# A change to a kernel

A Trainium2 kernel in Tile. Each change is traced through the code before it is run; then its result is given, and at the end why.

## The inputs

From the reference program:

~~~python
D_MODEL = 1024
BATCH = 1
SEQ = 128
DEPTH = 2
DEC_BATCH = 1
DEC_SEQ = 256
PAST_LEN = 128
GRID_W = 64
ROPE_THETA = 10000.0
EPS = 1e-6
Q_BLOCK = 128
N_MOD = 9
D_FF = 2816
DA_HEADS = 6
DA_QK = 32
DA_V = 2 * DA_QK
DA_WIDTH = DA_HEADS * DA_V
MLA_HEADS = 6
MLA_Q_RANK = 256
MLA_KV_RANK = 128
MLA_NOPE = 64
MLA_ROPE = 32
MLA_V = 64
MLA_WIDTH = MLA_HEADS * MLA_V
S5_WIDTH = D_MODEL - DA_WIDTH - MLA_WIDTH
S5_CH = 16
S5_GROUPS = S5_WIDTH // S5_CH
S5_STATE = 64
MIX_WIDTH = DA_WIDTH + MLA_WIDTH + S5_WIDTH
IN_SIZES = (DA_HEADS * 2 * DA_QK, DA_HEADS * 2 * DA_QK, DA_WIDTH, MLA_Q_RANK, MLA_KV_RANK, MLA_ROPE, S5_WIDTH)
IN_COLS = 3 * DA_WIDTH + MLA_Q_RANK + MLA_KV_RANK + MLA_ROPE + S5_WIDTH
kernel_name = 'hybrid_dit_diffattn_mla_s5_step'
F32 = jnp.float32
~~~

The reference program's inputs, by name, type and shape:

~~~text
x_prompt: float32 [1, 128, 1024]
x_sample: float32 [1, 256, 1024]
cache_diff_k: float32 [1, 2, 128, 6, 64]
cache_diff_v: float32 [1, 2, 128, 6, 64]
cache_mla_ckv: float32 [1, 2, 128, 128]
cache_mla_kpe: float32 [1, 2, 128, 32]
state_s5_re: float32 [1, 2, 2, 16, 64]
state_s5_im: float32 [1, 2, 2, 16, 64]
c: float32 [1, 1024]
c_ctx: float32 [1024]
w_ada: float32 [2, 1024, 9216]
b_ada: float32 [2, 9216]
norm_w: float32 [2, 3, 1024]
ffn_w_in: float32 [2, 2, 1024, 5632]
ffn_w_out: float32 [2, 2, 2816, 1024]
w_in: float32 [2, 1024, 1824]
diff_lambda: float32 [2, 4, 32]
diff_subln_w: float32 [2, 64]
mla_q_norm_w: float32 [2, 256]
mla_w_q_up: float32 [2, 256, 576]
mla_kv_norm_w: float32 [2, 128]
mla_w_kv_up: float32 [2, 128, 768]
s5_a_re: float32 [2, 2, 16, 64]
s5_a_im: float32 [2, 2, 16, 64]
s5_log_step: float32 [2, 2, 16]
s5_b_re: float32 [2, 2, 16, 64, 16]
s5_b_im: float32 [2, 2, 16, 64, 16]
s5_c_re: float32 [2, 2, 16, 16, 64]
s5_c_im: float32 [2, 2, 16, 16, 64]
s5_d: float32 [2, 16, 16]
s5_w_glu: float32 [2, 256, 256]
s5_b_glu: float32 [2, 256]
w_out: float32 [2, 1024, 1024]
final_norm_w: float32 [1024]
~~~

## The kernel

This version passes the check below. Parts that the changes do not touch are left out, as marked.

~~~python
import math
from contextlib import ExitStack
import numpy as np
import concourse.bass as bass
import concourse.tile as tile
from concourse import mybir
from concourse._compat import with_exitstack
F32 = mybir.dt.float32
FR = mybir.dt.float32r
I32 = mybir.dt.int32
AF = mybir.ActivationFunctionType
ALU = mybir.AluOpType
AX = mybir.AxisListType
D = 1024
NS = 256
NP = 128
NT = NS + NP
DEPTH = 2
NB = D // 128
DFF = 2816
NJ = DFF // 128
QUARTERS = ((0, 6), (6, 6), (12, 5), (17, 5))
HEADS = 6
EPS = 1e-6
GW = 64
NCH = NT // 8
RAWB, SPB = 3, 2
# ... lines 28 to 36 stand in the diff
    out, o = {}, 0
    for name, n in spec:
        out[name] = (o, o + n)
# ... lines 40 to 45 stand in the diff
    d = {}
    x = np.concatenate([a['x_sample'][0], a['x_prompt'][0]], 0)
    d['xT'] = x.reshape(NT, NB, 128).transpose(2, 1, 0).reshape(128, NB * NT)
    w = a['w_ada']
# ... lines 50 to 55 stand in the diff
        s = m.shape[:-1]
        return np.moveaxis(m.reshape(s + (8, 2, 16)), -2, -3).reshape(s + (256,))
    w = a['w_in']
    u = perm_cols(w[..., 1568:1824])
    q, k, v = (w[..., 384 * i:384 * i + 384].reshape(2, D, 3, 128) for i in range(3))
    cols = [u] + [m for b in range(3) for m in (q[:, :, b], k[:, :, b])]
    cols += [v[:, :, 0], v[:, :, 1], v[:, :, 2], w[..., 1408:1536], w[..., 1152:1408], w[..., 1472:1568]]
    w = np.concatenate(cols, -1).reshape(2, 8, 128, 1888)
    wa = w[..., :1792].reshape(2, 8, 128, WIN_PAIRS, 256).transpose(0, 2, 3, 1, 4).reshape(2, 128, 14336)
    wb = w[..., 1792:].transpose(0, 2, 1, 3).reshape(2, 128, 768)
    d['win'] = np.concatenate([wa, wb], -1)
    w = a['w_out']
    wc = np.moveaxis(perm_cols(np.moveaxis(w[:, 768:], 1, -1)), -1, 1)
    w = np.concatenate([w[:, :768], wc], 1)
    d['wout'] = w.reshape(2, 8, 128, 4, 256).transpose(0, 3, 2, 1, 4).reshape(2, 4, 128, 2048)
    qu = a['mla_w_q_up'].reshape(2, 2, 128, 576).transpose(0, 2, 1, 3).reshape(2, 128, 1152)
    kv = a['mla_w_kv_up'].reshape(2, 128, HEADS, 2, 64).transpose(0, 1, 3, 2, 4).reshape(2, 128, 768)
    gl = perm_cols(a['s5_w_glu'])
    gl = perm_cols(gl.transpose(0, 2, 1)).transpose(0, 2, 1)
    gl = gl.reshape(2, 2, 128, 256).transpose(0, 2, 1, 3).reshape(2, 128, 512)
    d['wsm'] = np.concatenate([qu, kv, gl], -1)
    def bmat(m):
        return m.reshape(2, 2, 8, 2, 64, 16).transpose(0, 3, 4, 1, 2, 5).reshape(2, 128, 256)
    def cmat(m):
        return m.reshape(2, 2, 8, 2, 16, 64).transpose(0, 3, 5, 1, 2, 4).reshape(2, 128, 256)
# ... lines 81 to 86 stand in the diff
    small = {
        'a_re': gstate(a['s5_a_re']), 'a_im': gstate(a['s5_a_im']), 'lstep': gstate(np.ascontiguousarray(ls)),
        'h0': h0,
        'b_ada': a['b_ada'].reshape(144, 128).T, 'nw': a['norm_w'].reshape(48, 128).T,
        'fnw': a['final_norm_w'].reshape(8, 128).T, 'qnw': a['mla_q_norm_w'].reshape(4, 128).T,
# ... lines 92 to 97 stand in the diff
    d['lam'] = np.broadcast_to(a['diff_lambda'].reshape(1, 256), (128, 256))
    d['kc'] = a['cache_diff_k'][0].reshape(2, 128, 3, 128).transpose(0, 3, 2, 1).reshape(2, 128, 384)
    d['vc'] = a['cache_diff_v'][0].reshape(2, 128, 384)
    d['ckvc'] = a['cache_mla_ckv'][0].transpose(0, 2, 1)
    d['kpec'] = a['cache_mla_kpe'][0].transpose(0, 2, 1)
    t = np.arange(NS)
    inv = np.float32(10000.0) ** (-np.arange(8, dtype=np.float32) / np.float32(8))
    cs, sn = [], []
    for pos in (t // GW, t % GW):
        ang = pos.astype(np.float32)[:, None] * inv[None, :]
        c, s = np.cos(ang), np.sin(ang)
        cs += [c, c]
# ... lines 110 to 116 stand in the diff
        'ident': np.eye(128, dtype=np.float32), 'cos': cs.reshape(128, 64),
        'sin': sn.reshape(128, 64),
        'mask16': (p[:, None] % 16 == np.arange(16)[None]).astype(np.float32),
        'hsum': (p[:, None] // 64 == np.arange(32)[None]).astype(np.float32) / np.float32(64),
        'hsel': (p[None] // 64 == p[:, None] % 32).astype(np.float32),
        'perm': (p[:, None] == (p[None] ^ 8)).astype(np.float32),
        'cosF': np.concatenate([pc] * 4, 0), 'sinF': np.concatenate([ps] * 4, 0),
    }
    d['const'] = np.concatenate([const[n] for n, _ in _CONST], 1)
    return {k: np.ascontiguousarray(v, dtype=np.float32) for k, v in d.items()}
_OUTS = {'yT': (128, NB * NT), 'ndk': (2, 128, 384), 'ndv': (2, 128, 384), 'nckv': (2, 128, 128),
         'nkpe': (2, 32, 128), 'ns5': (2, 128, 32)}
def _unlayout(o):
    y = o['yT'].reshape(128, NB, NT).transpose(2, 1, 0).reshape(NT, D)
    s5 = o['ns5'].reshape(2, 2, 64, 2, 2, 8).transpose(3, 0, 4, 5, 1, 2).reshape(2, 1, 2, 2, 16, 64)
    c = np.ascontiguousarray
    return (c(y[NS:][None]), c(y[:NS][None]), c(o['ndk'].reshape(2, 128, 3, 128).transpose(0, 3, 2, 1).reshape(1, 2, 128, 6, 64)),
            c(o['ndv'].reshape(1, 2, 128, 6, 64)), c(o['nckv'].transpose(0, 2, 1)[None]),
            c(o['nkpe'].transpose(0, 2, 1)[None]), c(s5[0]), c(s5[1]))
@with_exitstack
def trunk(ctx, tc, I, O):
    nc = tc.nc
    V, S, G, T = nc.vector, nc.scalar, nc.gpsimd, nc.tensor
    cst = ctx.enter_context(tc.tile_pool(name="cst", bufs=1))
    wp = ctx.enter_context(tc.tile_pool(name="wp", bufs=3))
    sp = ctx.enter_context(tc.tile_pool(name="sp", bufs=1))
    dr = ctx.enter_context(tc.tile_pool(name="dr", bufs=2, space=bass.MemoryType.DRAM))
    psp = ctx.enter_context(tc.tile_pool(name="psp", bufs=7, space=bass.MemoryType.PSUM))
# ... lines 145 to 153 stand in the diff
    cosT = co[:, CO['cos'][0]:CO['cos'][1]].rearrange("p (t e) -> p t e", t=2)
    sinT = co[:, CO['sin'][0]:CO['sin'][1]].rearrange("p (t e) -> p t e", t=2)
    perm = co[:, CO['perm'][0]:CO['perm'][1]]
    cosF = co[:, CO['cosF'][0]:CO['cosF'][1]]
    sinF = co[:, CO['sinF'][0]:CO['sinF'][1]]
# ... lines 159 to 165 stand in the diff
    V.memset(lsum[:, 1], 1.0 / 256)
    epst = cst.tile([128, 1], F32, name="epst")
    V.memset(epst, EPS)
    def tt(out, a, b, op, eng=None):
        return (eng or V).tensor_tensor(out, a, b, op=op)
    def mul(out, a, b, eng=None):
        return tt(out, a, b, ALU.mult, eng)
    def add(out, a, b, eng=None):
        return tt(out, a, b, ALU.add, eng)
    def sub(out, a, b, eng=None):
        return tt(out, a, b, ALU.subtract, eng)
    def ts(out, a, s1, s2=None, op0=ALU.mult, op1=ALU.add):
        if s2 is None:
            V.tensor_scalar(out, a, s1, None, op0=op0)
        else:
            V.tensor_scalar(out, a, s1, s2, op0=op0, op1=op1)
    def stt(out, a, s, b, op0, op1):
        V.scalar_tensor_tensor(out, a, s, b, op0=op0, op1=op1)
    def act(out, a, f, **k):
        S.activation(out, a, f, **k)
    def mm3(out, whi, wlo, xhi, xlo, first, last):
        T.matmul(out, whi, xhi, start=first, stop=False)
        T.matmul(out, whi, xlo, start=False, stop=False)
        T.matmul(out, wlo, xhi, start=False, stop=last)
    def load(src, n=2048):
        raw = wp.tile([128, 2048], F32, tag="raw", name="raw", bufs=RAWB)
        nc.sync.dma_start(raw[:, :n], src)
        return raw
    def split(view, k, n):
        hi = wp.tile([128, 1024], FR, tag="whi", name="whi", bufs=SPB)
        lo = wp.tile([128, 1024], FR, tag="wlo", name="wlo", bufs=SPB)
        h = hi[:, :k * n].rearrange("p (k n) -> p k n", k=k)
        l = lo[:, :k * n].rearrange("p (k n) -> p k n", k=k)
# ... lines 199 to 204 stand in the diff
    first_steps = set()
    def fill(n=1):
        for _ in range(n):
            if fillers:
                fillers.pop(0)()
    conds = cst.tile([128, 8, 32], F32, name="conds")
    V.memset(conds, 0.0)
    act(conds[:, :, 0:2], SMV('cond').rearrange("p (k c) -> p k c", c=2), AF.Silu)
    adaT = [cst.tile([128, 72, 2], F32, name=f"adaT{l}") for l in range(DEPTH)]
    bada = SMV('b_ada').rearrange("p (l b) -> p l b", l=2)
    def ada_steps(l, g):
        w = 512 if g < 4 else 256
        units = 8 if g < 4 else 4
        st = {}
        def unit(u):
            raw = load(I['wada'][l, g * 8 + u])
            if u == 0:
                st['ps'] = psp.tile([128, 512], F32, tag="ada", name="adaps", bufs=1)
            ps = st['ps']
            for kk in range(8 // units):
                k = u * (8 // units) + kk
                for q in range(4):
                    c0 = kk * 1024 + q * w
                    T.matmul(ps[32 * q:32 * q + 32, 0:w], conds[:, k, :], raw[:, c0:c0 + w],
                             start=(k == 0), stop=(k == 7))
            if u == units - 1:
                ad = sp.tile([128, 512], F32, tag="ad", name="ad")
                act(ad[:, :w], ps[:, :w], AF.Copy)
                pt = bank("adapt")
                nch = w // 128
                for c in range(nch):
                    T.transpose(pt[:, c * 128:(c + 1) * 128], ad[:, c * 128:(c + 1) * 128], ident)
                b0 = g * 16
                pv = pt[:, 0:nch * 128].rearrange("p (c q x) -> p q c x", c=nch, q=4)[:, :, :, 0:2]
                ov = adaT[l][:, b0:b0 + 4 * nch, :].rearrange("p (q c) x -> p q c x", c=nch)
                bv = bada[:, l, b0:b0 + 4 * nch].rearrange("p (q c) -> p q c", c=nch)
                for q in range(4):
                    add(ov[:, q], pv[:, q], bv[:, q, :, None].broadcast_to([128, nch, 2]))
        return [lambda u=u: unit(u) for u in range(units)]
    def mods(l, i):
        s = cst.tile([128, 8, 2], F32, name=f"mod{l}{i}")
        nw = SMV('nw').rearrange("p (l i k) -> p l i k", l=2, i=3)[:, l, i, :]
        stt(s, adaT[l][:, (3 * i + 1) * 8:(3 * i + 1) * 8 + 8, :], 1.0, nw[:, :, None].broadcast_to([128, 8, 2]),
            ALU.add, ALU.mult)
        return s, adaT[l][:, 3 * i * 8:3 * i * 8 + 8, :]
    def gates(l, i):
        g = adaT[l][:, (3 * i + 2) * 8:(3 * i + 2) * 8 + 8, :]
        if i == 1:
            return g
        h = cst.tile([128, 8, 2], F32, name=f"gate{l}{i}")
        ts(h, g, 0.5)
        return h
    xT = cst.tile([128, NB, NT], F32, name="xTt")
    CR = ((0, 0, NS), (1, NS, NT))
    def new_h():
        return [[sp.tile([128, NT + 2], FR, tag=f"h{x}{k}", name=f"h{x}{k}") for k in range(NB)] for x in "hl"]
    class Norm:
        def __init__(self):
            self.acc = sp.tile([128, NT], F32, tag="acc", name="acc")
        def block(self, k):
            if k == 0:
                act(self.acc, xT[:, 0, :], AF.Square)
            else:
# ... lines 268 to 277 stand in the diff
        act(a, v, AF.Sqrt, bias=epst[:p])
        r = sp.tile([128, n], F32, tag="sq", name="rs_r", bufs=2)[:p]
        V.reciprocal(r, a)
        stt(a, v, EPS, r, ALU.add, ALU.mult)
        stt(a, a, -0.5, r, ALU.mult, ALU.mult)
        out = sp.tile([128, n], F32, tag=tag, name="rs_out", bufs=2)[:p]
        stt(out, a, 1.5, r, ALU.add, ALU.mult)
        return out
    def ffn_h_block(h, s, sh, k):
        hh, hl = h[0][k], h[1][k]
        for c, a, b in CR:
            act(hh[:, a:b], xT[:, k, a:b], AF.Copy, scale=s[:, k, c:c + 1])
            stt(hl[:, a:b], xT[:, k, a:b], s[:, k, c:c + 1], hh[:, a:b], ALU.mult, ALU.subtract)
        G.tensor_copy(hh[:, NT:NT + 2], sh[:, k, :])
        sub(hl[:, NT:NT + 2], sh[:, k, :], hh[:, NT:NT + 2], G)
    def x_update(ps, m2, g):
        for h in range(2):
            m = 2 * m2 + h
            for c, a, b in CR:
                stt(xT[:, m, a:b], ps[h][:, a:b], g[:, m, c:c + 1], xT[:, m, a:b], ALU.mult, ALU.add)
# ... lines 298 to 304 stand in the diff
            hq = {}
            def new_quarter(q):
                hq[q] = (fp.tile([128, 6, NT], FR, tag="hidh", name="hidh", bufs=2),
                         fp.tile([128, 6, NT], FR, tag="hidl", name="hidl", bufs=2))
            st = {}
            def up_post(j, ps):
                q = [n for n, (a, c) in enumerate(QUARTERS) if a <= j < a + c][0]
                if q not in hq:
                    new_quarter(q)
                dh, dl = hq[q]
                jj = j - QUARTERS[q][0]
                if 'R' not in st:
                    st['R'] = norm.rstd()
                R = st['R']
                bb = fp.tile([128, 2, 2], F32, tag="bb", name="bb", bufs=2)
                t = fp.tile([128, 2, NT], F32, tag="t", name="t")
                for z in (1, 0):
                    V.tensor_copy(bb[:, z], ps[z][:, NT:NT + 2])
                    mul(t[:, z], ps[z][:, 0:NT], R)
                sl = fp.tile([128, NT], F32, tag="sl", name="sl", bufs=2)
                for c, a, b in CR:
                    act(sl[:, a:b], t[:, 1, a:b], AF.Silu, bias=bb[:, 1, c:c + 1])
                    stt(sl[:, a:b], t[:, 0, a:b], bb[:, 0, c:c + 1], sl[:, a:b], ALU.add, ALU.mult)
                act(dh[:, jj, :], sl, AF.Copy)
                st['last'] = sub(dl[:, jj, :], sl, dh[:, jj, :])
            def up_weights(j):
                raw = load(I['wfi'][l, i, j]).rearrange("p (k z n) -> p k z n", k=8, z=2)
                return [split(raw[:, :, z, :], 8, 128) for z in range(2)]
            def up(j):
                w = up_weights(j)
                ps = [bank("up"), bank("up")]
# ... lines 336 to 339 left out
                up_post(j, ps)
            def up_first():
                ws = [up_weights(j) for j in range(1)]
                pss = [[bank("up"), bank("up")] for _ in range(1)]
                for k in range(NB):
                    for w, ps in zip(ws, pss):
                        for z in range(2):
                            mm3(ps[z][:, :NT + 2], w[z][0][:, k, :], w[z][1][:, k, :], hh[k], hl[k],
                                k == 0, k == NB - 1)
                for j in range(1):
                    up_post(j, pss[j])
            def down(q, m2):
                j0, n = QUARTERS[q]
                raw = load(I['wfo'][l, i, m2, :, j0 * 256:(j0 + n) * 256], n * 256)
                raw = raw[:, :n * 256].rearrange("p (k z n) -> p k z n", k=n, z=2)
                ps = [bank("down"), bank("down")]
                dh, dl = hq[q]
                for z in range(2):
                    w = split(raw[:, :, z, :], n, 128)
                    for k in range(n):
                        mm3(ps[z][:, :NT], w[0][:, k, :], w[1][:, k, :], dh[:, k, :], dl[:, k, :],
                            k == 0, k == n - 1)
                g = gate()
                x_update(ps, m2, g)
                if q == 3:
                    after(2 * m2)
                    after(2 * m2 + 1)
                fill_after()
            def fill_after():
                if fillers and fillers[0] in first_steps:
                    with tc.issue_after(st['last'].ins):
# ... lines 371 to 378 stand in the diff
            for q in range(4):
                for m2 in range(4):
                    down(q, m2)
                if q + 2 < 4:
                    j0, n = QUARTERS[q + 2]
                    for j in range(j0, j0 + n):
                        up(j)
                        fill_after()
            while any(f in prepset for f in fillers):
                fill_after()
# ... lines 389 to 396 stand in the diff
        ts(xc, x, -87.0, 88.0, ALU.max, ALU.min)
        ts(kf, xc, 1.0 / math.log(2.0), MAGIC, ALU.mult, ALU.add)
        ts(kf, kf, MAGIC, None, ALU.subtract)
        ts(pw, kf, 127.0, 8388608.0, ALU.add, ALU.mult)
        stt(r, kf, -LN2H, xc, ALU.mult, ALU.add)
        stt(r, kf, -LN2L, r, ALU.mult, ALU.add)
        ts(p, r, 1.0 / 5040)
        for f in (720, 120, 24, 6, 2, 1):
            stt(p, p, 1.0 / f, r, ALU.add, ALU.mult)
        stt(out, p, 1.0, pw.bitcast(F32), ALU.add, ALU.mult)
    def vsin(out, th, n, shift):
        kf, r = tmp(n), tmp(n)
        ts(kf, th, 1.0 / (2 * math.pi), 0.25 if shift else 0.0)
        ts(kf, kf, MAGIC, None, ALU.add)
        ts(kf, kf, MAGIC, None, ALU.subtract)
        stt(r, kf, -PI2[0], th, ALU.mult, ALU.add)
        stt(r, kf, -PI2[1], r, ALU.mult, ALU.add)
        stt(r, kf, -PI2[2], r, ALU.mult, ALU.add)
        if shift:
            ts(r, r, math.pi / 2, None, ALU.add)
        ts(r, r, 3.1415925, -3.1415925, ALU.min, ALU.max)
        act(out, r, AF.Sin)
    def cmul(ore, oim, ar, ai, br, bi, m, n=None):
# ... lines 420 to 423 left out
        sub(ore, m[0], m[1])
        add(oim, m[2], m[3])
    lamv = cst.tile([128, 2], F32, name="lamv")
    lbr = cst.tile([128, 32], F32, name="lbr")
    lbi = cst.tile([128, 32], F32, name="lbi")
    cor = cst.tile([128, 32], F32, name="cor")
    coi = cst.tile([128, 32], F32, name="coi")
    zc = cst.tile([128, 32], F32, name="zc")
    zs = cst.tile([128, 32], F32, name="zs")
    r8 = cst.tile([128, 32], F32, name="r8")
    def s5_common():
        lt = sp.tile([128, 256], F32, tag="acc", name="lt")
        nc.scalar.dma_start(lt, I['lam'])
        lv = lt.rearrange("p (l x n) -> p l x n", l=2, x=4)
        pr = sp.tile([128, 2, 2, 32], F32, tag="sq", name="lamp", bufs=2)
        mul(pr, lv[:, :, 0::2, :], lv[:, :, 1::2, :])
        ein = tmp(36)
        V.tensor_reduce(ein[:, 32:36].rearrange("p (l x) -> p l x", l=2), pr, axis=AX.X, op=ALU.add)
        V.tensor_copy(ein[:, 0:32], SMV('lstep'))
        eo = tmp(36)
        vexp(eo, ein, 36)
        le = eo[:, 32:36].rearrange("p (l x) -> p l x", l=2)
        sub(lamv, le[:, :, 0], le[:, :, 1])
        for l in range(2):
            ts(lamv[:, l:l + 1], lamv[:, l:l + 1], 0.8 - 0.6 * math.exp(-0.3 * l), None, ALU.add)
        x, th, e, c, s_ = tmp(32), tmp(32), tmp(32), tmp(32), tmp(32)
        mul(x, SMV('a_re'), eo[:, 0:32])
        mul(th, SMV('a_im'), eo[:, 0:32])
# ... lines 452 to 456 left out
        m = [tmp(32) for _ in range(4)]
# ... lines 458 to 461 left out
        for _ in range(2):
            m = [tmp(32) for _ in range(4)]
            a, b = tmp(32), tmp(32)
# ... lines 465 to 467 left out
        d, n1, d2 = tmp(32), tmp(32), tmp(32)
        mul(d, SMV('a_re'), SMV('a_re'))
        mul(d2, SMV('a_im'), SMV('a_im'))
        add(d, d, d2)
# ... lines 472 to 483 left out
    def s5_prep(l, s5p):
        P = {'pool': s5p}
        c0 = 16 * l
        work = {}
        def powers():
            raw = cur['fp'].tile([128, 512], F32, tag="s5raw", name="s5b")
# ... lines 490 to 502 left out
            h0 = SMV('h0')[:, 32 * l:32 * l + 32].rearrange("p (r g) -> p r g", r=2)
# ... lines 504 to 512 left out
        def bbar():
            raw = work['raw']
# ... lines 515 to 526 left out
        def otab(d, hf):
# ... lines 528 to 534 left out
            sh = [128, 2, 9, 16]
# ... lines 536 to 544 left out
        def gtab(d, hf):
# ... lines 546 to 548 left out
            sh = [128, 2, 8, 16]
# ... lines 550 to 564 left out
        def kext():
            o, bd = P['O'], work['bd']
            pk = bank("kext")
# ... lines 568 to 590 left out
        def etab():
# ... lines 592 to 599 left out
            while n < 16:
# ... lines 601 to 606 left out
                sh = [128, 16, n]
# ... lines 608 to 627 left out
    def mixer(l, h, norm, P, s5stack, after, gate):
        oh, ol = [None], [None]
        with ExitStack() as ctx2:
            mp = ctx2.enter_context(tc.tile_pool(name="mix", bufs=1, reuse_waits="tile"))
# ... lines 632 to 638 left out
            def weights(u):
                n = 256 if u < WIN_PAIRS else 96
                raw = load(I['win'][l, :, 2048 * u:2048 * u + 8 * n], 8 * n)[:, :8 * n]
                raw = raw.rearrange("p (k n) -> p k n", k=8)
# ... lines 643 to 645 left out
            def product(u, outer=False):
                m = 128 if u < WIN_PAIRS else 96
                ws = weights(u)
                pss = [bank("pj") for _ in ws]
# ... lines 650 to 659 left out
                bb = mp.tile([128, 2], F32, tag="bb", name="bb", bufs=3)
# ... lines 661 to 666 left out
            def biased(dst, t, bb, c, p=slice(0, 128)):
                _, a, b = CR[c]
                act(dst, t[p, a:b], AF.Identity, bias=bb[p, c:c + 1])
            def rope_f(dst, src, p=slice(0, 128)):
                ps = bank("rot")
# ... lines 672 to 728 left out
            def s5_scan(d, px):
# ... lines 730 to 741 left out
                h2 = mp.tile([128, 2, 384], F32, tag="t768", name="hst", bufs=4)
                for r in range(2):
                    xv = m[2 * r].rearrange("p (g n) -> p g n", g=8)[:, :, n0]
# ... lines 745 to 762 left out
            def s5_demod(d):
                E = P['E']
                h2 = hst[d]
# ... lines 766 to 781 left out
                    V.tensor_copy(fr[:, :, :, nh], P['h0'][p, :, d * 8:d * 8 + 8])
                    if nz is not None:
                        V.memset(fr[:, :, :, nz], 0.0)
            def norm_blocks(tiles, sums, w, dsts):
                ps = bank("nps")
                for i, grp in enumerate(tiles):
                    for j, t in enumerate(grp):
                        sq = t384("nsq")
# ... lines 790 to 793 left out
                for i, grp in enumerate(tiles):
                    pr = bank("npr")
# ... lines 796 to 846 left out
            ckT = mp.tile([128, 512], F32, tag="ckT", name="ckT")
# ... lines 848 to 887 left out
            kpT = mp.tile([96, 512], F32, tag="kpT", name="kpT")
# ... lines 889 to 896 left out
            ap = ctx2.enter_context(tc.tile_pool(name="att", bufs=1, side="right", reuse_waits="tile"))
            wsm = ap.tile([128, 768], F32, tag="wsm", name="wsm")
            nc.scalar.dma_start(wsm, I['wsm'][l, :, 1152:1920])
            wk, wv = wsm[:, 0:384], wsm[:, 384:768]
# ... lines 901 to 945 left out
            def da_keys(b):
                kbd = ap.tile([128, 4, 512], F32, tag="kbd", name="kbd", bufs=2)
                kbds[b] = kbd
                G.memset(kbd, 0.0)
                for i in range(4):
                    p = slice(32 * i, 32 * i + 32)
                    ts(kbd[p, i, :], kT[p, b, :], DA_SCALE)
# ... lines 953 to 957 left out
            class DA:
                def __init__(self, b, h2, t, wt):
                    self.b, self.h2, self.t, self.wt = b, h2, t, wt
                    self.n, self.k0 = (384, 0) if t < 2 else (128, 384)
                def scores(self):
                    t, n = self.t, self.n
                    scs = []
                    for c in range(2):
                        sc = bank("sc")[:, :n]
                        T.matmul(sc, qT[:, self.b, t * 128:(t + 1) * 128],
                                 kbds[self.b][:, 2 * self.h2 + c, self.k0:self.k0 + n], start=True, stop=True)
                        scs.append(sc)
                    (e0, e1), r = softmax(scs, n)
                    mul(r[:, 1:2], r[:, 1:2], lamv[:, l:l + 1])
                    ts(e1, e1, r[:, 1:2])
                    stt(e0, e0, r[:, 0:1], e1, ALU.mult, ALU.subtract)
                    self.w = e0
                def finish(self):
                    wT, wTp = self.wt[self.h2]
                    t = self.t
                    wtrans(wT[:, :, t * 128:(t + 1) * 128] if t < 2 else wTp, self.w, self.n // 128)
                    if t == 2 and self.h2 == 1:
# ... lines 980 to 992 stand in the diff
                    self.n, self.k0 = (384, 0) if t < 2 else (128, 384)
                def scores(self):
                    t, n = self.t, self.n
                    sc = bank("sc")[:, :n]
                    T.matmul(sc, qT2[:, self.h, t * 128:(t + 1) * 128], kTs[self.h][:, self.k0:self.k0 + n],
                             start=True, stop=True)
                    (e,), r = softmax([sc], n)
                    ts(e, e, r[:, 0:1])
# ... lines 1001 to 1013 left out
            def mla_q(t):
                if not wqb:
                    wqb.append(load(I['wsm'][l, :, 0:1152], 1152)[:, :1152].rearrange("p (k n) -> p k n", k=2))
                wq = wqb[0]
                for z in range(2):
                    pq = bank("pq")
                    for k in range(2):
                        T.matmul(pq[:, 0:288], cT[:, k, t * 128:(t + 1) * 128], wq[:, k, 288 * z:288 * z + 288],
# ... lines 1022 to 1026 left out
            def mla_v(t):
                pt = bank("vt2p")
                T.matmul(pt[:, :384], ckT[:, t * 128:(t + 1) * 128], wv, start=True, stop=True)
                S.copy(vt2[:, t], pt[:, :384])
            def mla_qT(h_):
                pt = bank("qt2p")
                for t in range(3):
                    T.transpose(pt[:96, t * 128:(t + 1) * 128], qt2[:, t, h_ * 96:h_ * 96 + 96], ident)
                act(qT2[:, h_], pt[:96, :NT], AF.Copy, scale=MLA_SCALE)
            seqs = []
            for kind in ('da', 'mla'):
                sq_ = []
                for b in range(3):
                    wt = []
                    for h2 in range(2):
                        for t in range(3):
                            sq_.append((kind, b, h2, t, wt))
                seqs.append(sq_)
            units = []
            da, mla = seqs
            units = da[:6]
            for i in range(12):
                units += [mla[i], da[6 + i]]
            units += mla[12:]
            pre = {}
            early = ([lambda t=t: mla_q(t) for t in range(3)] + [lambda t=t: mla_v(t) for t in range(4)] +
                     [lambda h_=h_: mla_qT(h_) for h_ in range(6)])
# ... lines 1054 to 1063 stand in the diff
            for i in range(-LEAD, len(units) + LOOK):
                for f in pre.get(i + LEAD, []):
                    f()
                if 0 <= i < len(units):
                    kind, b, h2, t, wt = units[i]
                    if t == 0:
                        wt.append(wtiles())
                    objs[i] = DA(b, h2, t, wt) if kind == 'da' else MLA(2 * b + h2, t, wt)
# ... lines 1072 to 1076 left out
            for m2 in range(4):
                raw = load(I['wout'][l, m2]).rearrange("p (k z n) -> p k z n", k=8, z=2)
                ps = [bank("pout"), bank("pout")]
                for z in range(2):
                    w = split(raw[:, :, z, :], 8, 128)
                    for k in (6, 7, 0, 1, 2, 3, 4, 5):
                        mm3(ps[z][:, :NT], w[0][:, k, :], w[1][:, k, :], oh[0][k][:, :NT], ol[0][k][:, :NT],
                            k == 6, k == 5)
                x_update(ps, m2, gate())
                after(2 * m2)
                after(2 * m2 + 1)
                fill()
    def lazily(f):
        box = []
        def get():
            if not box:
# ... lines 1093 to 1102 stand in the diff
        p, steps = s5_prep(l, pool)
        prepset.update(steps)
# ... lines 1105 to 1125 stand in the diff
            if a:
                out.append(a.pop(0))
            if b:
                out.append(b.pop(0))
        return out
    fillers += ada_steps(0, 1) + inter(ada_steps(0, 2), prep)
    def drain(n):
        while len(fillers) > n:
            fill()
    for l in range(DEPTH):
        nx = {}
        def after_last(k):
            if k == 0:
                nx['n'] = Norm()
            nx['n'].block(k)
            act(xT[:, k], xT[:, k], AF.Copy, scale=SMV('fnw')[:, k:k + 1])
        def after_h(l2, i2):
            def f(k):
                if k == 0:
                    nx['n'] = Norm()
                    nx['s'], nx['sh'] = mods(l2, i2)
                    nx['h'] = new_h()
                nx['n'].block(k)
                ffn_h_block(nx['h'], nx['s'], nx['sh'], k)
            return f
# ... lines 1151 to 1157 stand in the diff
                fillers += ada_steps(1, 0) + ada_steps(1, 1) + ada_steps(1, 2)
        else:
            fillers += ada_steps(1, 3) + ada_steps(1, 4)
        mixer(l, nx['h'], nx['n'], P, s5stack, after_h(l, 2), lazily(lambda: gates(l, 1)))
        if not last:
            s5stack, P, prep = open_s5(l + 1)
            fillers += prep
        open_ffn()
        ffn(l, 1, nx['h'], nx['n'], lazily(lambda: gates(l, 2)), after_last if last else after_h(l + 1, 0), 4)
# ... lines 1167 to 1178 stand in the diff
    import concourse.bacc as bacc
    from concourse.bass_utils import run_bass_kernel_spmd
    arrays = _layout(inputs)
    nc = bacc.Bacc("TRN2", target_bir_lowering=False, num_devices=1)
    ins = {n: nc.dram_tensor(f"in_{n}", arrays[n].shape, F32, kind="ExternalInput").ap() for n in _NAMES}
    outs = {n: nc.dram_tensor(f"out_{n}", s, F32, kind="ExternalOutput").ap() for n, s in _OUTS.items()}
    with tile.TileContext(nc, schedule_with_timeline_sim=True) as tc:
        trunk(tc, ins, outs)
    r = run_bass_kernel_spmd(nc, [{f"in_{n}": arrays[n] for n in _NAMES}], core_ids=[0])
    return _unlayout({n: np.asarray(r.results[0][f"out_{n}"]) for n in _OUTS})
~~~

## The check

Each version is built for the chip and then run in the instruction-level simulator with its race detector on. The run must end, and the outputs must be finite and agree with the reference within bounds. A version can fail by a data race, a semaphore race, a deadlock, NaN or inf, wrong values, a read of memory that it has not written, or a refusal by the build. The simulator fills memory that was never written with NaN and refuses most reads of bytes that still belong to an earlier tile. Tile gives a tile its slot at its first write; tiles of one tag take their slots in the order in which the code first writes them, while other ready work may be reordered; a deadlock over slots is found when the kernel is built.

## Change 1, to the kernel above

~~~diff
--- before.py
+++ after.py
@@ -28,9 +28,9 @@
 WIN_PAIRS = 7
 DA_SCALE = 32 ** -0.5
 MLA_SCALE = 96 ** -0.5
-_SMALL = (('a_re', 32), ('a_im', 32), ('lstep', 32), ('h0', 64),
-          ('b_ada', 144), ('nw', 48), ('fnw', 8), ('qnw', 4), ('kvnw', 2), ('subln', 2),
-          ('bglu', 4), ('d', 4), ('cond', 16))
+_SMALL = (('cond', 16), ('sel', 4), ('b_ada', 144), ('nw', 48),
+          ('a_re', 32), ('a_im', 32), ('lstep', 32), ('h0', 64),
+          ('fnw', 8), ('qnw', 4), ('kvnw', 2), ('subln', 2), ('bglu', 4), ('d', 4))
 _CONST = (('ident', 128), ('cos', 64), ('sin', 64), ('mask16', 16), ('hsum', 32), ('hsel', 128),
           ('perm', 128), ('cosF', 256), ('sinF', 256))
 def _offsets(spec):
@@ -40,6 +40,7 @@
         o += n
     return out, o
 SM, NSMALL = _offsets(_SMALL)
+NEARLY = SM['a_re'][0]
 CO, NCONST = _offsets(_CONST)
 def _layout(inp):
     a = {k: np.asarray(v) for k, v in inp.items()}
@@ -50,6 +51,7 @@
     wa = w[:, :, :8192].reshape(2, 8, 128, 4, 2048).transpose(0, 3, 1, 2, 4).reshape(2, 32, 128, 2048)
     wb = w[:, :, 8192:].reshape(2, 4, 2, 128, 1024).transpose(0, 1, 3, 2, 4).reshape(2, 4, 128, 2048)
     d['wada'] = np.concatenate([wa, wb], 1)
+    d['wada'][0, :8] = w[0, :, :2048].reshape(8, 128, 2, 8, 128).transpose(3, 1, 0, 2, 4).reshape(8, 128, 2048)
     d['wfi'] = a['ffn_w_in'].reshape(2, 2, 8, 128, 2, NJ, 128).transpose(0, 1, 5, 3, 2, 4, 6).reshape(2, 2, NJ, 128, 2048)
     d['wfo'] = a['ffn_w_out'].reshape(2, 2, NJ, 128, 4, 256).transpose(0, 1, 4, 3, 2, 5).reshape(2, 2, 4, 128, NJ * 256)
     def perm_cols(m):
@@ -81,6 +83,7 @@
     d['s5'] = np.concatenate([bmat(a['s5_b_re']), bmat(a['s5_b_im']), cmat(a['s5_c_re']), cmat(a['s5_c_im'])], -1)
     def gstate(m):
         return m.reshape(2, 2, 8, 2, 64).transpose(3, 4, 0, 1, 2).reshape(128, 32)
+    p = np.arange(128)
     ls = np.broadcast_to(a['s5_log_step'][..., None], (2, 2, 16, 64))
     h0 = np.stack([gstate(a['state_s5_re'][0]), gstate(a['state_s5_im'][0])], 1)
     h0 = h0.reshape(128, 2, 2, 16).transpose(0, 2, 1, 3).reshape(128, 64)
@@ -92,6 +95,7 @@
         'kvnw': a['mla_kv_norm_w'].T, 'subln': np.concatenate([a['diff_subln_w'].T] * 2, 0),
         'bglu': perm_cols(a['s5_b_glu']).reshape(4, 128).T,
         'd': a['s5_d'].reshape(2, 2, 128).transpose(2, 0, 1).reshape(128, 4),
+        'sel': np.stack([p // 64 * 2 + p % 32 == n for n in range(4)], 1).astype(np.float32),
         'cond': np.stack([a['c'][0], a['c_ctx']], 1).reshape(8, 128, 2).transpose(1, 0, 2).reshape(128, 16),
     }
     d['small'] = np.concatenate([small[n] for n, _ in _SMALL], 1)
@@ -110,7 +114,6 @@
         sn += [-s, s]
     cs = np.concatenate(cs, 1).astype(np.float32).reshape(2, 128, 32).transpose(1, 0, 2)
     sn = np.concatenate(sn, 1).astype(np.float32).reshape(2, 128, 32).transpose(1, 0, 2)
-    p = np.arange(128)
     pc = cs.transpose(1, 0, 2).reshape(NS, 32).T
     ps = sn.transpose(1, 0, 2).reshape(NS, 32).T
     const = {
@@ -145,9 +148,8 @@
     def bank(name):
         return psp.tile([128, 512], F32, tag="P", name=name)
     sm = cst.tile([128, NSMALL], F32, name="sm")
-    nc.scalar.dma_start(sm, I['small'])
+    nc.scalar.dma_start(sm[:, :NEARLY], I['small'][:, :NEARLY])
     co = cst.tile([128, NCONST], F32, name="co")
-    nc.scalar.dma_start(co, I['const'])
     def SMV(n):
         return sm[:, SM[n][0]:SM[n][1]]
     ident = co[:, CO['ident'][0]:CO['ident'][1]]
@@ -159,7 +161,7 @@
     mask16 = co[:, CO['mask16'][0]:CO['mask16'][1]]
     hsum = co[:, CO['hsum'][0]:CO['hsum'][1]]
     hsel = co[:, CO['hsel'][0]:CO['hsel'][1]]
-    ones = cst.tile([128, 128], F32, name="ones")
+    ones = cst.tile([128, 1], F32, name="ones")
     V.memset(ones, 1.0 / D)
     lsum = cst.tile([128, 2, 32], F32, name="lsum")
     V.memset(lsum[:, 0], 1.0 / 128)
@@ -199,6 +201,8 @@
         act(h, view, AF.Copy)
         sub(l, view, h)
         return h, l
+    def tmp(n, dt=F32):
+        return sp.tile([128, n], dt, tag="tiny", name="tiny", bufs=12)
     fillers = []
     cur = {}
     prepset = set()
@@ -268,10 +272,33 @@
                 sq = sp.tile([128, NT], F32, tag="sq", name="sq", bufs=2)
                 act(sq, xT[:, k, :], AF.Square)
                 add(self.acc, self.acc, sq)
-        def rstd(self):
+        def rstd(self, keep=True):
             pm = bank("pm")
-            T.matmul(pm[:, :NT], ones, self.acc, start=True, stop=True)
-            return rsqrt(pm[:, :NT], "R")
+            for t in range(3):
+                T.matmul(pm[:, t:t + 1], self.acc[:, 128 * t:128 * t + 128], ones, start=True, stop=True)
+            r = rsqrt_small(pm[:, 0:3], 3)
+            pr = bank("pr")
+            for t in range(3):
+                T.matmul(pr[:, 128 * t:128 * t + 128], r[:, t:t + 1].broadcast_to([128, 128]), ident,
+                         start=True, stop=True)
+            if not keep:
+                return pr[:, :NT]
+            R = sp.tile([128, NT], F32, tag="R", name="R", bufs=2)
+            act(R, pr[:, :NT], AF.Copy)
+            return R
+    def rsqrt_small(v, n):
+        x, i, y, a = tmp(n), tmp(n, I32), tmp(n, I32), tmp(n)
+        ts(x, v, EPS, None, ALU.add)
+        ts(i, x.bitcast(I32), 1, None, ALU.logical_shift_right)
+        ts(y, i, -1, 0x5f3759df)
+        y = y.bitcast(F32)
+        for _ in range(3):
+            mul(a, x, y)
+            stt(a, a, -0.5, y, ALU.mult, ALU.mult)
+            z = tmp(n)
+            stt(z, a, 1.5, y, ALU.add, ALU.mult)
+            y = z
+        return y
     def rsqrt(v, tag, p=128):
         n = v.shape[-1]
         a = sp.tile([128, n], F32, tag="sq", name="rs_a", bufs=2)[:p]
@@ -298,7 +325,7 @@
     def open_ffn():
         cur['stack'] = ExitStack()
         cur['fp'] = cur['stack'].enter_context(tc.tile_pool(name="ffn", bufs=1, reuse_waits="tile"))
-    def ffn(l, i, h, norm, gate, after, quiet=0):
+    def ffn(l, i, h, norm, gate, after, quiet=0, started=()):
         hh, hl = h
         fp = cur['fp']
         with cur['stack']:
@@ -371,8 +398,11 @@
                         fill()
                 else:
                     fill()
-            up_first()
-            for j in range(1, 12):
+            for j, ps in enumerate(started):
+                up_post(j, ps)
+            if not started:
+                up_first()
+            for j in range(max(1, len(started)), 12):
                 up(j)
                 if j >= quiet:
                     fill_after()
@@ -389,8 +419,6 @@
     MAGIC = 12582912.0
     LN2H, LN2L = 0.693145751953125, 1.42860677e-06
     PI2 = (6.28125, 0.0019350051879882812, 2 * math.pi - 6.28125 - 0.0019350051879882812)
-    def tmp(n, dt=F32):
-        return sp.tile([128, n], dt, tag="tiny", name="tiny", bufs=12)
     def vexp(out, x, n):
         xc, kf, r, p = tmp(n), tmp(n), tmp(n), tmp(n)
         pw = tmp(n, I32)
@@ -980,13 +1008,14 @@
                         po = pv(vtm, self.b, [w[0] for w in self.wt], [w[1] for w in self.wt])
                         V.tensor_copy(oT[:, self.b], po[:, :NT])
             kTs = {}
-            def mla_keys(h_):
+            def mla_keys(b):
                 pk = bank("pk")
-                T.matmul(pk[:64], wk[:, 64 * h_:64 * h_ + 64], ckT, start=True, stop=True)
-                k_ = ap.tile([96, 512], F32, tag="kTh", name="kTh", bufs=3)
-                S.copy(k_[0:64], pk[:64])
-                G.tensor_copy(k_[64:96], kpT[64:96])
-                kTs[h_] = k_
+                T.matmul(pk, wk[:, 128 * b:128 * b + 128], ckT, start=True, stop=True)
+                for h2 in range(2):
+                    k_ = ap.tile([96, 512], F32, tag="kTh", name="kTh", bufs=3)
+                    (S.copy if h2 else V.tensor_copy)(k_[0:64], pk[64 * h2:64 * h2 + 64])
+                    G.tensor_copy(k_[64:96], kpT[64:96])
+                    kTs[2 * b + h2] = k_
             class MLA:
                 def __init__(self, h_, t, wt):
                     self.h, self.t, self.wt = h_, t, wt
@@ -1054,10 +1083,8 @@
             for i, f in enumerate(early):
                 pre.setdefault(i, []).append(f)
             for i, (kind, b, h2, t, wt) in enumerate(units):
-                if t == 0 and kind == 'mla':
-                    pre.setdefault(i, []).append(lambda h_=2 * b + h2: mla_keys(h_))
-                if t == 0 and h2 == 0 and kind == 'da':
-                    pre.setdefault(i, []).append(lambda b=b: da_keys(b))
+                if t == 0 and h2 == 0:
+                    pre.setdefault(i, []).append(lambda b=b, f=da_keys if kind == 'da' else mla_keys: f(b))
             LEAD, LOOK = 2, 3
             pre.setdefault(30 + LOOK + LEAD, []).append(da_out)
             objs = {}
@@ -1093,10 +1120,6 @@
                 box.append(f())
             return box[0]
         return get
-    a0 = ada_steps(0, 0)
-    for f in a0[:2]:
-        f()
-    s5_common()
     def open_s5(l):
         st = ExitStack()
         pool = st.enter_context(tc.tile_pool(name="s5", bufs=1, side="right", reuse_waits="tile"))
@@ -1105,21 +1128,54 @@
         if l:
             first_steps.update(steps[:1])
         return st, p, steps
+    NF = 3
+    xv = I['xT'].rearrange("p (k n) -> p k n", k=NB)
+    def start(stp):
+        norm, h = Norm(), new_h()
+        s = cst.tile([128, 8, 2], F32, name="mod00")
+        nw = SMV('nw').rearrange("p (l i k) -> p l i k", l=2, i=3)[:, 0, 0, :]
+        av = adaT[0][:, 0:16, :].rearrange("p (z k) x -> p z k x", z=2)
+        bv = bada[:, 0, 0:16].rearrange("p (z k) -> p z k", z=2)
+        pss = [[bank("up"), bank("up")] for _ in range(NF)]
+        nx = 0
+        for k in range(NB):
+            while nx < min(NB, k + 1 + k // 2):
+                nc.sync.dma_start(xT[:, nx], xv[:, nx])
+                norm.block(nx)
+                nx += 1
+            raw = stp.tile([128, 2048], F32, tag="araw", name="araw", bufs=4)
+            nc.sync.dma_start(raw, I['wada'][0, k])
+            wr = stp.tile([128, NF, 256], F32, tag="wr", name="wr", bufs=4)
+            nc.sync.dma_start(wr, I['wfi'][0, 0, 0:NF, :, 256 * k:256 * k + 256].rearrange("j p n -> p j n"))
+            ps = psp.tile([128, 512], F32, tag="ada", name="adaps", bufs=1)
+            for kk in range(8):
+                for z in range(2):
+                    q = 32 * (2 * z + kk % 2)
+                    T.matmul(ps[q:q + 32, 0:128], conds[:, kk, :], raw[:, 256 * kk + 128 * z:256 * kk + 128 * z + 128],
+                             start=(kk < 2), stop=(kk > 5))
+            ad = stp.tile([128, 128], F32, tag="ad0", name="ad0", bufs=2)
+            act(ad, ps[:, 0:128], AF.Copy)
+            T.matmul(ps[:, 128:132], ad, SMV('sel'), start=True, stop=True)
+            add(av[:, :, k, :], ps[:, 128:132].rearrange("p (z x) -> p z x", z=2),
+                bv[:, :, k, None].broadcast_to([128, 2, 2]))
+            stt(s[:, k], av[:, 1, k], 1.0, nw[:, k:k + 1].broadcast_to([128, 2]), ALU.add, ALU.mult)
+            ffn_h_block(h, s, av[:, 0], k)
+            wh, wl = split(wr, NF, 256)
+            for j in range(NF):
+                for z in range(2):
+                    c = slice(128 * z, 128 * z + 128)
+                    mm3(pss[j][z][:, :NT + 2], wh[:, j, c], wl[:, j, c], h[0][k], h[1][k], k == 0, k == NB - 1)
+            if k == 0:
+                nc.scalar.dma_start(sm[:, NEARLY:], I['small'][:, NEARLY:])
+                nc.scalar.dma_start(co[:, 0:128], I['const'][:, 0:128])
+            if k == 1:
+                s5_common()
+        return norm, h, pss
+    open_ffn()
+    with tc.tile_pool(name="start", bufs=1, side="right", reuse_waits="tile") as stp:
+        norm, h, pss = start(stp)
+    nc.scalar.dma_start(co[:, 128:], I['const'][:, 128:])
     s5stack, P, prep = open_s5(0)
-    open_ffn()
-    for f in a0[2:]:
-        f()
-    nc.sync.dma_start(xT, I['xT'].rearrange("p (k n) -> p k n", k=NB))
-    for f in prep[:8]:
-        f()
-    prep = prep[8:]
-    norm = Norm()
-    for k in range(NB):
-        norm.block(k)
-    s, sh = mods(0, 0)
-    h = new_h()
-    for k in range(NB):
-        ffn_h_block(h, s, sh, k)
     def inter(a, b):
         out = []
         while a or b:
@@ -1151,7 +1207,7 @@
         last = l + 1 == DEPTH
         if l:
             open_ffn()
-        ffn(l, 0, h, norm, lazily(lambda: gates(l, 0)), after_h(l, 1))
+        ffn(l, 0, h, norm, lazily(lambda: gates(l, 0)), after_h(l, 1), 0, () if l else pss)
         if l == 0:
             fillers += ada_steps(0, 3) + ada_steps(0, 4)
             if not last:
@@ -1167,12 +1223,11 @@
         norm = nx['n']
         if not last:
             h = nx['h']
-    R = norm.rstd()
+    R = norm.rstd(keep=False)
     yv = O['yT'].rearrange("p (k n) -> p k n", k=NB)
     for k in range(0, NB, 2):
-        eng = G if k == 4 else V
         for z in (k, k + 1):
-            mul(xT[:, z], xT[:, z], R, eng)
+            mul(xT[:, z], xT[:, z], R)
         (nc.sync if k % 4 else nc.scalar).dma_start(yv[:, k:k + 2], xT[:, k:k + 2])
 _NAMES = ('xT', 'wada', 'wfi', 'wfo', 'win', 'wout', 'wsm', 's5', 'small', 'lam', 'kc', 'vc', 'ckvc', 'kpec', 'const')
 def kernel(**inputs):
~~~

### Trace

1. The diff, hunk by hunk.
- `_SMALL` is reordered and gains `sel`; `NEARLY` = 16+4+144+48 = 212.
- `wada[0, :8]` gets a new layout; `sel` is built; `p` moves up.
- The `sm` load is cut to `[:, :NEARLY]`; the early `co` load goes; `ones` becomes [128, 1]; `tmp` moves up.
- `rstd`: three N=1 matmuls, `rsqrt_small` (tag `tiny`, bufs 12), three broadcast matmuls with `ident`, banks `pm` and `pr`.
- `ffn` takes `started`.
- `mla_keys(b)` makes two `kTh` tiles (bufs 3) per call; `pre` is keyed on `h2 == 0`.
- `start`: six `P` banks, the `ada` bank, pool `start`, late loads of `sm` and `co`.
- The final scale reads `R` from PSUM, on V only.

2. Layout of `wada[0, :8]`. The axes (kk, p, z, k, n) are transposed to (k, p, kk, z, n), so the column is 256·kk+128·z+n, as `raw` is sliced. z=0 is shift block k and z=1 is scale block k, matching `av` as (z k) over blocks 0 to 15.

3. The `ada` bank in `start`. `q = 32*(2z + kk%2)` gives four groups, one per quadrant, each started at kk<2. The Trainium skill, PSUM — Partial Sum Buffer, states that groups in different quadrants of one bank are independent. Rows 0,1 and 32,33 hold z=0; rows 64,65 and 96,97 hold z=1. `sel`: `p//64*2 + p%32 == n` picks p=0,32 for n=0, p=1,33 for n=1 and p=64,96 for n=2. For n=2, p=2,34 also match, and for n=3, p=3,35; those rows are zero because `conds` columns 2 to 31 are memset to 0. The sums are right. The `sel` matmul has `start=True` on columns 128:132 after `ad` is copied, so no open group loses its bits.

4. Late loads. `cond`, `sel`, `b_ada` and `nw` lie below column 212. `sm[:, NEARLY:]` is loaded at k=0, before `s5_common()` at k=1. `ident` is `co[:, 0:128]`, loaded at k=0 and first read in `rstd` or later. `co[:, 128:]` is loaded before `open_s5(0)`. The x loop bound `min(8, k+1+k//2)` is 1, 2, 4, 5, 7, 8, so block k is loaded before `ffn_h_block(..., k)`.

5. Slots around `start`. `pss` holds 6 of the 7 `P` banks. At `up_post(0)`, `rstd` takes `pm` as the seventh. Does `pr` need an eighth? `pm` is read only by `ts(x, v, EPS, ...)`, which frees it, and `pr` is written later. `R` is copied to SBUF and `pr` is freed. No cycle forms. `s5_common` writes `lt` under tag `acc` (bufs 1) at k=1, while `norm.acc` was written at k=0 and lives until `rstd` in `ffn`. So `lt` has to wait for that `rstd`. Does `rstd` wait on `s5_common`? Its `tiny` tiles come after those of `s5_common` in tag order. `ein = tmp(36)` is first written by the `tensor_reduce` of `pr` (`lamp`), and `lamp` is the product of `lv`, a view of `lt`.

6. Following that chain in code order, with NB=8:
- k=0: `norm.block(0)` writes `self.acc` (tag `acc`, pool `sp`, bufs=1). The slot is taken.
- k=1: `norm.block(1)` writes `sq` #1 (tag `sq`, bufs=2), and `add` reads it.
- k=1, end: `nc.scalar.dma_start(lt, I['lam'])` needs the single `acc` slot, which is freed only after the last reader of `norm.acc`.
- `mul(pr, lv[...], lv[...])` is the first write of `lamp`, tag `sq`, and it needs `lt`.
- k=2: `norm.block(2)` does `act(sq, xT[:, 2, :], AF.Square)`, the first write of the next `sq` tile, which comes after `lamp` in tag order.
- `add(self.acc, self.acc, sq)` for blocks 2 to 7 needs those tiles, and the matmuls of `rstd` read `acc` after them.

The cycle is: `lt` waits for the release of `acc`; the release waits for block 2's `add`; that waits for its `sq`; that `sq` waits for `lamp`; `lamp` waits for `lt`. A free second `sq` slot does not break it, since first writes within a tag keep code order. The removed lines called `s5_common()` before `norm = Norm()` and its blocks, so `lt` was released before `acc` was written; that order goes with them. The name `lt` does not separate the tiles, since `tag="acc"` is explicit on both. The cycle does not depend on timing and is found at build.

7. `rsqrt_small` numerics. The shift is exact on raw bits. `ts(y, i, -1, 0x5f3759df)` runs in fp32, with rounding of about 128 units in 2^30, which is a relative seed error near 1e-5. Three Newton steps from 3.4% give 2e-3, 5e-6 and then fp32 level. The I32 bitcast and the integer immediate on a shift are new operand forms; the Trainium skill does not say whether the build accepts them. Seven `tiny` tiles fit in 12 slots.

8. `rstd` matmuls. `acc[:, 128t:128t+128]` as the stationary operand against `ones` [128, 1] gives the token means on partitions. Each matmul is a single start/stop group, so cleared bits leave the data of the other columns intact. The broadcast gives out[m, n] = r[n, t], the right value on all partitions. The step-0 stationary operand is a possible refusal, not a shown one. In the tail, `mul(xT, xT, R)` has one PSUM input and runs on V; GpSimd is removed.

9. `kTh`, bufs 3. `units` = da[0:6], then mla[i] at 6+2i for i<12, then mla[12:] at 30 to 35. `pre[j]` runs at trip j−2. `mla_keys(0)` at trip 4 writes heads 0 and 1. `mla_keys(1)` (unit 18) at trip 16 writes heads 2 and 3. Head 0 is last read at unit 10, so heads 1, 2 and 3 are three live tiles. Head 1's last unit is 16. `mla_keys(2)` at trip 28 writes heads 4 and 5; head 2 ended at unit 22 and head 3 ends at unit 28, so three are live. The lines that call `scores` are left out. The copy from `pk[64:128]` to `k_[0:64]` has one input, from PSUM. V and S read different quadrants of `pk`.

10. `ffn` with `started`: `up_post` runs for j=0,1,2, then `range(3, 12)`. `split(wr, 3, 256)` uses 768 of 1024 columns. Pool `start` takes 4·8192 + 4·3072 + 2·512 = 46,080 bytes per partition and closes before `s5` opens; the total cannot be formed from the printed lines.

11. Weighing. The values, late loads and PSUM groups close on their lines. The operand forms in steps 7 and 8 and the space of step 10 are possible refusals only. The cycle of step 6 through tags `acc` and `sq` holds on every schedule and follows from printed lines. The forecast is a deadlock reported when the kernel is built.

Verdict before the run: it deadlocks (chance of passing: 5 in 100).

### Result

The version deadlocked.

~~~text
DeadlockException: Deadlock detected!
Tile et_3511 (needed by I-3512, InstMemset from kernel.py::621) is waiting for a slot of tag 'bd' of pool 'ffn' (bufs=1); all of that tag's slots are held by bd_1754.
Tile lt_239 (needed by I-240, InstDMACopy from kernel.py::464) is waiting for a slot of tag 'acc' of pool 'sp' (bufs=1); all of that tag's slots are held by acc_99.
Tile s5c_1892 (needed by I-1893, InstDMACopy from kernel.py::559) is waiting for a slot of tag 's5raw' of pool 'ffn' (bufs=1); all of that tag's slots are held by s5b_1582.
Tile bb_789 (needed by I-793, InstTensorCopy from kernel.py::349) is waiting for a slot of tag 'bb' (without tag= or offset=, a tile's tag is its name) of pool 'ffn' (bufs=2); all of that tag's slots are held by bb_763, bb_776.
Tile whi_884 (needed by I-886, InstActivation from kernel.py::187) is waiting for a slot of tag 'whi' (without tag= or offset=, a tile's tag is its name) of pool 'wp' (bufs=2); all of that tag's slots are held by whi_804, whi_808.
Tile raw_1115 (needed by I-1116, InstDMACopy from kernel.py::194) is waiting for a slot of tag 'raw' (without tag= or offset=, a tile's tag is its name) of pool 'wp' (bufs=3); all of that tag's slots are held by raw_1040, raw_882, raw_961.
If the tiles on a line above must be live at the same time, raise bufs= for their tag or give some of them another tag.
  line 1240, in kernel: with tile.TileContext(nc, schedule_with_timeline_sim=True) as tc:
~~~

## Trying a fix

Step 6 found this fault: `lt_239` waits for the one slot of tag `acc` in pool `sp`, held by `acc_99`, whose later adds stand behind `lamp` in tag `sq`. A repair can take `lt` out of `acc`; tag `R` has two slots, unused until `rstd`.

~~~diff
--- before.py
+++ after.py
@@ -461,5 +461,5 @@
     r8 = cst.tile([128, 32], F32, name="r8")
     def s5_common():
-        lt = sp.tile([128, 256], F32, tag="acc", name="lt")
+        lt = sp.tile([128, 256], F32, tag="R", name="lt", bufs=2)
         nc.scalar.dma_start(lt, I['lam'])
         lv = lt.rearrange("p (l x n) -> p l x n", l=2, x=4)
~~~

`lt` can now load while `norm.acc` lives, so `lamp` is computed and the `sq` tiles of blocks 2 to 7 follow. The slots of `R` hold 384 columns against 256 for `lt`, so no space is added, and `lt` ends at the `mul` into `lamp`. The other lines of the message look like followers. Left-out users of `R`, and the operand forms of `rsqrt_small` that the deadlock kept from running, remain the risks; they seem small. Chance of passing: 84 in 100.

The patched version passed the check.

The pass confirms that taking `lt` out of `acc` cures the fault and that no second one was hidden. The left-out users of `R` were built and simulated with it, so they bring no deadlock either. The patched version was not run on a chip. All of the change is kept. `lt` now shares two slots with `R`. On account of `lt`, the later tiles of that tag wait at most for the `mul` into `lamp`. A tag of its own in `sp` would also break the cycle, at 1 KiB more per partition; it was not tried, and the printed lines do not show whether that space is free.

## Why change 1 failed

The deciding rule is the check's: Tile gives a slot at a tile's first write, and tiles of one tag are first written in the order of the code. A tile that holds the single slot of a tag must therefore not need, before its last use, anything that waits for a later tile of that tag. Before the change `s5_common()` ran ahead of `norm = Norm()`, so `lt` was done with the slot before `self.acc` was written.

On a chip. The build stops while the instructions are being ordered, so no program exists and nothing reaches a chip.

The trace in hindsight. Steps 5 and 6 decided it, and their chain through `lamp` and the later `sq` tiles holds. Step 8 holds: its words on the PSUM input and GpSimd describe the final scale. Step 7's count of seven `tiny` tiles holds, as 4+3. The patched version keeps the I32 shift, the step-0 stationary operand and pool `start`, so the build accepts these and the space suffices. Step 9 rested on left-out lines calling `scores`; the patched version shows no deadlock on `kTh`.

To carry over. When a call is moved later in the code, list the tags that its tiles borrow (here `acc` with bufs=1 and `sq`) and check whether a long-lived tile of that tag is now written first and still needs tiles that follow in tag order.
